# A change to a kernel

A Trainium2 kernel in raw Bass. Each change is traced through the code before it is run; then its result is given, and at the end why.

## The inputs

From the reference program:

~~~python
D_MODEL = 1024
BATCH = 1
SEQ = 512
DEPTH = 1
N_META = 16
BLOCK = 128
LEAD = BLOCK
FOX_HD = 64
FOX_HEADS = D_MODEL // FOX_HD
FOX_W = FOX_HEADS * FOX_HD
RET_HEADS = 4
RET_DK = D_MODEL // (2 * RET_HEADS)
RET_DV = 2 * RET_DK
RET_QK = RET_HEADS * RET_DK
RET_V = RET_HEADS * RET_DV
D_FF = ((8 * D_MODEL // 3 + 127) // 128) * 128
IN_SIZES = (FOX_W, FOX_W, FOX_W, FOX_HEADS, RET_QK, RET_QK, RET_V, RET_V, D_MODEL, D_MODEL)
N_IN = sum(IN_SIZES)
IN_SPLITS = [int(s) for s in np.cumsum(IN_SIZES)[:-1]]
EPS = 1e-6
GN_EPS = 1e-5
ROPE_BASE = 10000.0
FORGET_BIAS_INIT = 3.0
NEG = -1e30
_first_inputs = first_inputs
_narrow_inputs = first_inputs
CHUNK = 64
EPS_2 = 1e-5
N_BRANCH = 2
GMLP_BLOCK = 128
GMLP_WIDTH = 1024
GMLP_GROUPS = 8
GMLP_GDIM = GMLP_WIDTH // GMLP_GROUPS
SSM_INNER = 2 * D_MODEL
SSM_HEAD_DIM = 64
SSM_HEADS = SSM_INNER // SSM_HEAD_DIM
SSM_GROUPS = 4
SSM_HPG = SSM_HEADS // SSM_GROUPS
SSM_STATE = 128
SSM_CONV = 4
SSM_CHUNK = CHUNK
def setup_inputs(seed=0):
    out = dict(first_inputs(seed))
    for name, value in second_inputs(seed + 1).items():
        if name != "x":
            out[name + "_2"] = value
    for name, value in third_inputs(seed + 2).items():
        if name != "x":
            out[name + "_3"] = value
    return out
def setup_inputs(seed=0):
    import zlib
    import numpy as np
    out = dict(_drawn_inputs(seed))
    spreads = {}
    factors = {}
    for name, (base, spread) in spreads.items():
        noise = np.random.default_rng([zlib.crc32(name.encode()), seed]).standard_normal(out[name].shape)
        drawn = base * np.exp(spread * noise) if base else spread * noise
        out[name] = jnp.asarray(drawn.astype(out[name].dtype))
    for name, factor in factors.items():
        out[name] = (out[name] * factor).astype(out[name].dtype)
    return out
~~~

## The kernel

This version passes the check below. Parts that the changes do not touch are left out, as marked.

~~~python
from contextlib import ExitStack
import numpy as np
import concourse.bass as bass
from concourse import mybir
F32 = mybir.dt.float32
ALU = mybir.AluOpType
ACT = mybir.ActivationFunctionType
AX = mybir.AxisListType
P = 128
T = 512
META = 16
TM = T + META
# ... lines 13 to 17 left out
KF = FF // P
WEIGHT_SLOTS = 4
SLOT = 2048
NEG = -1e30
WORK = 35200
SCRATCH = KF * TM
TEMPS = SCRATCH + 4 * TM
H_SUMS = TEMPS + 4 * TM
C_SETS = H_SUMS + KF // 2 * 3 * HALF
# ... lines 27 to 32 stand in the diff
    def __init__(self, handle, start):
        self.h = handle
        self.start = start
    def __call__(self, n):
        assert n > 0
        return self.h, self.start + n
class Semaphores:
    def __init__(self, nc, ctx, count):
        self.free = [[ctx.enter_context(nc.semaphore(f"stage_signal_{i}")), 0] for i in range(count)]
    def take(self, total):
        handle, start = self.free.pop(0)
        self.free.append([handle, start + total])
        return Signal(handle, start)
class Own:
    def __init__(self, sem):
        self.sem, self.n, self.eng = Signal(sem, 0), 0, None
    def of(self, eng):
        self.eng = eng
        return self
# ... lines 52 to 55 left out
    def wait(self, n=None):
        self.eng.wait_ge(*self.sem(self.n if n is None else n))
class Product:
    def __init__(self, stream, weights, kt, slots, columns, width, ksplit=1, depth=None):
        self.stream, self.kt, self.slots, self.columns, self.width, self.ksplit = stream, kt, slots, columns, width, ksplit
# ... lines 61 to 63 left out
        self.first = stream.slots_planned
        self.loads = list(stream.loads)
        self.groups = slots // ksplit
# ... lines 67 to 73 left out
    def slot(self, u):
        s = self.slot_of(u)
        return self.stream.ring[:, s * SLOT:s * SLOT + self.kt * self.width].rearrange("p (k n) -> p k n", n=self.width)
    def send(self, eng, k):
        u = k % WEIGHT_SLOTS
        if self.first + k >= WEIGHT_SLOTS:
            eng.wait_ge(self.stream.used, self.first + k - WEIGHT_SLOTS + 1)
        k0 = (k % self.ksplit) * self.kt
        kt = min(self.kt, self.depth - k0)
        for c0, width, column in self.columns(k // self.ksplit):
# ... lines 84 to 93 left out
    def wait_full(self, pe, k):
        s = self.slot_of(k % WEIGHT_SLOTS)
        pe.wait_ge(self.stream.full[s], self.loads[s] + (k // WEIGHT_SLOTS + 1) * 16 * self.parts)
# ... lines 97 to 104 left out
class WeightStream:
    def __init__(self, nc, ctx):
        self.ring = ctx.enter_context(nc.sbuf_tensor("weight_ring", [P, WEIGHT_SLOTS * SLOT], F32))
        self.full = [ctx.enter_context(nc.semaphore(f"weight_slot_full_{s}")) for s in range(WEIGHT_SLOTS)]
        self.used = ctx.enter_context(nc.semaphore("weight_slots_used"))
# ... lines 110 to 112 left out
        self.at = 0
# ... lines 114 to 122 left out
class Kernel:
    def __init__(self, nc, ctx):
        self.nc, self.ctx = nc, ctx
        self.sems = Semaphores(nc, ctx, 146)
        self.own_act, self.own_dve, self.own_pool = (Own(ctx.enter_context(nc.semaphore(f"own_{name}"))) for name in ("act", "dve", "pool"))
        self.stream = WeightStream(nc, ctx)
        self.ps = ctx.enter_context(nc.psum_tensor("psum", [P, 8 * T], F32))
# ... lines 130 to 134 left out
        self.work = self.sb(ctx, "work", WORK)
        self.x_landed = [self.sems.take(16) for _ in range(KD)]
        self.gain_landed, self.tables_landed, self.constants = self.sems.take(16), self.sems.take(16 * 4), self.sems.take(1)
    def bank(self, b, width=T, rows=P, at=0):
        return self.ps[0:rows, b * T + at:b * T + at + width]
    def wide(self, b, width, rows=P):
        return self.bank(b, rows=rows) if width == T else self.ps[0:rows, b * T:(b + 2) * T].rearrange("p (h n) -> p h n", n=T)[:, :, 0:HALF]
    def sb(self, ctx, name, width, rows=P):
        return ctx.enter_context(self.nc.sbuf_tensor(name, [rows, width], F32))
def split(ap):
    return ap.rearrange("p (h n) -> p h n", n=HALF)
class TileNorm:
    def __init__(self, K, X, U, gain, eps, made, width=T, bank=6):
        self.K, self.X, self.U, self.gain, self.eps, self.made, self.width, self.first_bank = K, X, U, gain, eps, made, width, bank
# ... lines 149 to 152 left out
    def take_signals(self):
        take = self.K.sems.take
# ... lines 155 to 162 left out
    def u(self, c):
        return self.U[:, c * TM:c * TM + self.width]
# ... lines 165 to 172 left out
    def tile_act(self, act, c):
        act.wait_ge(*self.made(c + 1))
        act.activation(self.u(c), self.x(c), ACT.Copy, scale=self.gain(c)).then_inc(self.unscaled.h, 1)
# ... lines 176 to 195 left out
        K, own = self.K, self.K.own_act.of(act)
        r = self.r() if self.width == T else split(self.r())
        act.wait_ge(*self.summed(1))
        own(act.activation(r, K.wide(self.first_bank, self.width), ACT.Ln, scale=1.0 / D, bias=K.eps[self.eps][:, :]))
        own.wait()
        act.activation(r, r, ACT.Exp, scale=-0.5).then_inc(self.rooted.h, 1)
class ScaledNorm(TileNorm):
    first_free = None
    def take_signals(self):
        take = self.K.sems.take
# ... lines 206 to 209 left out
    def tile_act(self, act, c):
# ... lines 211 to 214 left out
        act.activation(self.u(c), self.x(c), ACT.Copy, scale=self.gain(c)).then_inc(self.unscaled.h, 1)
# ... lines 216 to 235 left out
class DoubleNorm(ScaledNorm):
# ... lines 237 to 241 left out
    def take_signals(self):
        take = self.K.sems.take
# ... lines 244 to 251 left out
        K = self.K
        gains = K.column["final_norm_w_2"], K.column["norm1_g_3"]
        dve.tensor_tensor(K.gains[:, :], *(K.vectors[:, at:at + KD] for at in gains), ALU.mult).then_inc(self.gained.h, 1)
    def tile_act(self, act, c):
# ... lines 256 to 262 left out
        act.activation(self.u(c), self.x(c), ACT.Copy, scale=self.K.gains[:, c:c + 1]).then_inc(self.unscaled.h, 1)
# ... lines 264 to 275 left out
    def late_sum_pe(self, pe):
        for c in (KD - 2, KD - 1):
            pe.wait_ge(*self.squared(c + 1))
            first = self.sum_of(pe, 6, self.square(c), start=False, stop=c == KD - 1)
            second = self.sum_of(pe, 7, self.second_square(c), start=False, stop=c == KD - 1)
        first.then_inc(self.summed.h, 1)
        second.then_inc(self.summed.h, 1)
    def root_act(self, act):
        K, own, r, second = self.K, self.K.own_act.of(act), self.first_r, self.second_r
        act.wait_ge(*self.summed(1))
        own(act.activation(r, K.bank(6), ACT.Ln, scale=1.0 / D, bias=K.eps[self.eps][:, :]))
        own.wait()
        act.activation(second, r, ACT.Exp, scale=-1.0).then_inc(self.rooted.h, 1)
# ... lines 289 to 291 left out
        own(act.activation(second, second, ACT.Ln, scale=1.0 / D, bias=K.eps[self.second_eps][:, :]))
        own.wait()
        act.activation(second, second, ACT.Exp, scale=-0.5).then_inc(self.rooted.h, 1)
    def scale_dve(self, dve, done):
        K, own, first, second = self.K, self.K.own_dve.of(dve), self.first_r, self.second_r
        dve.wait_ge(*self.rooted(1))
        dve.wait_ge(*self.summed(2))
        dve.tensor_tensor(second, second, K.bank(7), ALU.mult).then_inc(self.weighed.h, 1)
        dve.wait_ge(*self.rooted(3))
        own(dve.tensor_tensor(second, second, first, ALU.mult))
        own.wait()
        self.scale_tiles_dve(dve, second, done)
# ... lines 304 to 307 left out
class FeedForward:
    BANK = {1: 6, 2: 0, 6: 1, 3: 2, 4: 3, 5: 4, 7: 5}
    UP_ORDER, DOWN_ORDER = (1, 2, 3, 6, 5, 7, 4), (1, 2, 6, 5, 7, 3, 4)
    def __init__(self, K, X, U, up, down, norm, width=T, conv=None, out=None):
        self.K, self.X, self.U, self.up, self.down, self.norm, self.width, self.conv, self.out = K, X, U, up, down, norm, width, conv, out
        self.next = self.follower = self.tables = None
        self.H = width // 2
        take, n = K.sems.take, up.groups
        self.jobs = n - 1 + down.groups
        self.passed, self.half_sums, self.weight_sums = take(KD - 1), take(4), take(n - 1 + down.slots)
        self.one, self.three, self.five, self.copied = (take(self.jobs) for _ in range(4))
# ... lines 319 to 324 stand in the diff
        return self.two(self.K.work, WORK, first, second)
    def work(self, at, width=None):
        return self.K.work[:, at:at + (self.H if width is None else width)]
    def hidden(self, a, part=None):
        at = a * self.width
        return self.work(at, self.width) if part is None else self.work(at + part * self.H)
    def c_at(self, j, i=0, k=0):
        return C_SETS + (j % 2) * 4 * self.H + (2 * i + k) * self.H
    def u_at(self, n):
        return U_PARTS + {2: 0, 4: 1, 3: 2}[n] * self.H
    def m1(self):
        return self.work(U_PARTS + 3 * self.H)
# ... lines 337 to 340 left out
    def banks(self, m, n):
        at = self.BANK[m] * T
        if n == m:
            return self.K.ps[:, at:at + self.H]
        assert self.BANK[n] == self.BANK[m] + 1
        return self.K.ps[:, at:at + 2 * T].rearrange("p (h n) -> p h n", n=T)[:, :, 0:self.H]
    def twice(self, ap):
        return ap.unsqueeze(1).to_broadcast([P, 2, self.H])
    def sync(self, sp):
        K = self.K
# ... lines 351 to 354 left out
        if self.out is not None:
            written = K.sems.take(16 * KD)
# ... lines 357 to 360 left out
    def weights_of(self, plan, k):
        pairs = min(plan.kt, plan.depth - (k % plan.ksplit) * plan.kt) // 2
        n = k - 1 if plan is self.up else self.up.slots - 1 + k
        return n, pairs
    def sum_at(self, n, i):
        return W_SUMS + (n % 2) * 12 * P + i * 4 * P
    def sums_pool(self, pool, plan, k):
        K, own = self.K, self.K.own_pool.of(pool)
        n, pairs = self.weights_of(plan, k)
        at = plan.slot_of(k) * SLOT
        a = K.stream.ring[:, at:at + pairs * 4 * P].rearrange("p (q j i n) -> p q j i n", j=2, i=2, n=P)
        a11, a12, a21, a22 = (a[:, :, j, i, :] for i in range(2) for j in range(2))
        s1, s2, s4 = (by(self.work(self.sum_at(n, i), pairs * P), P) for i in range(3))
        plan.wait_full(pool, k)
        if n > 1:
            pool.wait_ge(K.stream.used, self.up.first + n)
        own(pool.tensor_tensor(s1, a21, a22, ALU.add))
        own.wait()
        own(pool.tensor_tensor(s2, s1, a11, ALU.subtract))
# ... lines 380 to 385 stand in the diff
        t1, t2, t4 = (self.hidden_sum(i, p) for i in range(3))
        pool.wait_ge(*self.products(2 * p + 2))
        own(pool.tensor_tensor(t1, b12, b11, ALU.subtract))
        own.wait()
        own(pool.tensor_tensor(t2, b22, t1, ALU.subtract))
        pool.tensor_tensor(b12, b22, b12, ALU.subtract)
        own.wait()
        pool.tensor_tensor(t4, b21, t2, ALU.subtract).then_inc(self.hidden_sums.h, 1)
    def hidden_sum(self, i, p):
        return self.work(H_SUMS + (i * (KF // 2) + p) * self.H)
# ... lines 396 to 403 stand in the diff
                self.hidden_sums_pool(pool, KF // 2 - 2 + k // 2)
    def first_bank(self, ct):
        return 4 + ct if self.width == T else 4 - 2 * ct
    def first_pe(self, pe):
        K, norm, up = self.K, self.norm, self.up
        up.wait_full(pe, 0)
        if self.width == T:
            pe.wait_ge(*norm.made(6))
        for ct in range(2):
            for kt in range(KD):
                if ct == 0:
                    pe.wait_ge(*norm.unscaled(kt + 1))
                w, flags = up.slot(0)[:, kt, ct * P:(ct + 1) * P], dict(start=kt == 0, stop=kt == KD - 1)
# ... lines 417 to 425 left out
    def strassen_pe(self, pe, plan, k, j, order, right):
        K, up = self.K, plan is self.up
        n, pairs = self.weights_of(plan, k)
        first, last_part = k % plan.ksplit == 0, k % plan.ksplit == plan.ksplit - 1
        a = plan.slot(k % WEIGHT_SLOTS)
        def left(m, p):
            if m in (3, 5, 6):
                at = self.sum_at(n, {5: 0, 6: 1, 3: 2}[m]) + p * P
                return self.work(at, P)
# ... lines 435 to 442 stand in the diff
                summed = True
                pe.wait_ge(*self.weight_sums(n + 1))
            for p in range(pairs):
                last = pe.matmul(K.ps[:, self.BANK[m] * T:self.BANK[m] * T + self.H], left(m, p), right(pe, m, p),
                                 start=first and p == 0, stop=last_part and p == pairs - 1)
# ... lines 448 to 453 stand in the diff
            if m == 3:
                pe.wait_ge(*self.read_first(2))
        elif m == 1:
            pe.wait_ge(*self.copied(j))
        elif m in (2, 6):
            pe.wait_ge(*self.read_three(j))
        elif m in (5, 7):
            pe.wait_ge(*self.read_five(j))
        else:
            pe.wait_ge(*(self.made(2 * pairs) if pairs > 0 else self.read_all(j)))
# ... lines 464 to 468 left out
        kt, part = {1: (0, 0), 2: (1, 0), 3: (1, 1), 7: (0, 1)}[m]
# ... lines 470 to 481 left out
        kt, half = {1: (0, 0), 2: (1, 0), 3: (1, 1), 7: (0, 1)}[m]
        return self.hidden(2 * p + kt, half)
    def tensor(self, pe):
        up, down = self.up, self.down
        self.first_pe(pe)
        for g in range(1, up.groups):
            self.strassen_pe(pe, up, g, g - 1, self.UP_ORDER, lambda pe, m, p: self.up_right(pe, g, m, p))
        for c in range(down.groups):
            for part in range(down.ksplit):
                self.strassen_pe(pe, down, c * down.ksplit + part, up.groups - 1 + c, self.DOWN_ORDER,
                                 lambda pe, m, p: self.down_right(pe, c, part, m, p))
    def scalar(self, act):
# ... lines 494 to 496 left out
        for g in range(self.up.groups):
# ... lines 498 to 500 left out
        self.silu_act(act, self.up.groups - 1)
        if self.next:
            self.next.prime_act(act)
        for c in range(self.down.groups):
            if self.next and c:
                self.next.tile_act(act, 2 * c - 2)
                self.next.tile_act(act, 2 * c - 1)
            self.copy_act(act, self.up.groups - 1 + c)
        if self.next:
# ... lines 510 to 515 stand in the diff
        act.activation(self.m1(), self.banks(1, 1), ACT.Copy).then_inc(self.copied.h, 1)
    def silu_act(self, act, g):
        gate = self.acc(0) if self.conv else self.work(self.c_at(g), self.width)
        act.wait_ge(*(self.opened(g + 1) if self.conv or g == 0 else self.read_all(g)))
        act.activation(gate, gate, ACT.Silu).then_inc(self.silus.h, 1)
    def vector(self, dve):
        up, down = self.up, self.down
        self.first_dve(dve)
        for g in range(1, up.groups):
            j = g - 1
# ... lines 526 to 531 stand in the diff
            dve.wait_ge(*up.done(g))
            dve.tensor_tensor(self.temps(self.c_at(g, 0, 1), self.c_at(g, 1, 0)), self.temps(self.u_at(4), self.u_at(3)),
                              self.banks(3, 4), ALU.add).then_inc(self.read_all.h, 1)
            if self.conv:
                dve.wait_ge(*self.read_all(g))
                self.convolve_dve(dve, g)
        self.product_dve(dve, up.groups - 1)
        if self.next:
            self.next.prepare_dve(dve)
        for c in range(down.groups):
# ... lines 542 to 545 left out
            self.down_dve(dve, up.groups - 1 + c, c)
    def first_dve(self, dve):
        K, norm = self.K, self.norm
        dve.wait_ge(*norm.rooted(1))
        for c in range(KD):
            dve.wait_ge(*(self.passed(c + 1) if c < KD - 1 else self.up.done(0)))
            dve.tensor_tensor(norm.u(c), norm.u(c), norm.r(), ALU.mult).then_inc(norm.scaled.h, 1)
        for i in range(2):
            raw = self.in_bank(self.work(self.c_at(0, i), self.width))
            dve.tensor_tensor(raw, K.wide(self.first_bank(i), self.width), self.in_bank(norm.r()), ALU.mult).then_inc(self.read_first.h, 1)
        if not self.conv:
            dve.wait_ge(*self.read_first(2))
            dve.sem_inc(self.opened.h, 1)
        u = self.U[:, 0:KD * TM].rearrange("p (q j n) -> p q j n", j=2, n=TM)
        b11, b12, b21, b22 = (u[:, :, j, k * self.H:(k + 1) * self.H] for j in range(2) for k in range(2))
        t1, t2, t4 = (by(self.work(U_SUMS + i * KD // 2 * self.H, KD // 2 * self.H), self.H) for i in range(3))
        dve.wait_ge(*norm.scaled(KD))
        dve.tensor_tensor(t1, b12, b11, ALU.subtract).then_inc(self.half_sums.h, 1)
        dve.wait_ge(*self.half_sums(1))
        dve.tensor_tensor(t2, b22, t1, ALU.subtract).then_inc(self.half_sums.h, 1)
# ... lines 566 to 577 stand in the diff
        dve.wait_ge(*self.read_three(j + 1))
        dve.wait_ge(*self.five(j + 1))
        own(dve.tensor_tensor(self.temps(self.u_at(4), self.u_at(3)), self.twice(self.work(self.u_at(2))), self.banks(5, 7), ALU.add))
        own.wait()
        dve.tensor_tensor(self.work(at), self.work(self.u_at(3)), self.banks(5, 5), ALU.add).then_inc(self.read_five.h, 1)
    def product_dve(self, dve, g):
        dve.wait_ge(*self.silus(g + 1))
        if self.conv:
            self.K.own_dve.wait(self.convolved)
            a, b = self.acc(0), self.acc(1)
        else:
            dve.wait_ge(*(self.read_all(g) if g else self.read_first(2)))
            a, b = self.work(self.c_at(g), self.width), self.work(self.c_at(g, 1), self.width)
        dve.tensor_tensor(self.hidden(g), a, b, ALU.mult).then_inc(self.products.h, 1)
    def convolve_dve(self, dve, g):
        K, own = self.K, self.K.own_dve.of(dve)
# ... lines 594 to 600 left out
        dve.wait_ge(*(self.read_all(g) if g else self.read_first(2)))
        before = [own(dve.tensor_scalar(acc[ct], raw[ct], weight[ct][0], vector(K, name_b)(channel[ct]), ALU.mult, ALU.add))
                  for ct in range(2)]
# ... lines 604 to 617 left out
    def down_dve(self, dve, j, c):
        own, at, up = self.K.own_dve.of(dve), 2 * c * TM, self.up.groups
# ... lines 620 to 622 left out
        dve.wait_ge(*(self.products(up) if c == 0 else self.made(2 * c)))
# ... lines 624 to 631 left out
        self.add_half(dve, other_tokens, self.banks(3, 4)).then_inc(self.made.h, 2)
# ... lines 633 to 636 left out
        self.buf, self.width, self.top = buf, width, 0
    def put(self, width):
        at = self.top
# ... lines 640 to 642 left out
    def __call__(self, at, width, rows=slice(0, P)):
        return self.buf[rows, at:at + width]
    def blocks(self, at, count, stride, width, rows=slice(0, P)):
# ... lines 646 to 649 left out
    def two(self, first, second, count, stride, width, rows=slice(0, P)):
        return self.strided(first, (stride, count), (second - first, 2), (1, width), rows=rows)
def by(ap, n):
    return ap.rearrange("p (x n) -> p x n", n=n)
# ... lines 654 to 659 left out
class Halves:
    H = T // 2
    def __init__(self, buf, pitch, start, stride, work, sums):
        self.buf, self.pitch, self.start, self.stride, self.work, self.sums = buf, pitch, start, stride, work, sums
    def tile(self, c, part):
        at = self.start + c * self.stride + part * self.H
# ... lines 666 to 669 left out
        at = self.sums(i, p)
        return self.work[:, at:at + count * self.H]
    def right(self, m, p):
        if m in (4, 5, 6):
            return self.sum({5: 0, 6: 1, 4: 2}[m], p)
        kt, part = {1: (0, 0), 2: (1, 0), 3: (1, 1), 7: (0, 1)}[m]
        return self.tile(2 * p + kt, part)
    def first_sums(self, eng, own, p, count):
        b11, b12, b21, b22 = (self.tiles(p, count, j, part) for j in range(2) for part in range(2))
        t1, t2, t4 = (by(self.sum(i, p, count), self.H) for i in range(3))
# ... lines 680 to 684 left out
    def last_sum(self, eng, p, count):
        b12, b22 = self.tiles(p, count, 0, 1), self.tiles(p, count, 1, 1)
        return eng.tensor_tensor(b12, b22, b12, ALU.subtract)
class ApartHalves(Halves):
    def right(self, m, p):
        return self.sum(3, p) if m == 7 else super().right(m, p)
    def last_sum(self, eng, p, count):
        b12, b22 = self.tiles(p, count, 0, 1), self.tiles(p, count, 1, 1)
        return eng.tensor_tensor(by(self.sum(3, p, count), self.H), b22, b12, ALU.subtract)
class Sevens:
    H = T // 2
    ORDER = (1, 2, 6, 5, 7, 3, 4)
    PLACE = {1: (0, 0), 2: (1, 0), 6: (1, 1), 5: (2, 0), 7: (2, 1), 3: (3, 0), 4: (3, 1)}
    def __init__(self, K, plans, banks, sums_at, parts_at, made=None, after=None, by_token=(), made_before=0):
        self.K, self.banks, self.sums_at, self.parts_at, self.made, self.made_before = K, banks, sums_at, parts_at, made, made_before
        self.after, self.by_token = after, by_token
        self.slots = [(plan, k) for plan in plans for k in range(plan.slots // (2 if plan in by_token else 1))]
        self.jobs = [(plan, c) for plan in plans for c in range(plan.groups)]
        take, n = K.sems.take, len(self.jobs)
        self.weight_sums = take(len(self.slots))
        self.one, self.copied, self.three, self.read_three, self.five, self.read_five = (take(n) for _ in range(6))
        self.results = n - plans[-1].groups if made else n
        self.read_all = take(self.results)
# ... lines 708 to 710 left out
    def slot(self, plan, k):
        return self.slots.index((plan, k))
# ... lines 713 to 716 left out
    def twice(self, ap):
        return ap.unsqueeze(1).to_broadcast([P, 2, self.H])
# ... lines 719 to 728 left out
    def sums_pool(self, pool, n, before_last=lambda: None):
        K, own = self.K, self.K.own_pool.of(pool)
# ... lines 731 to 734 left out
        at, pairs = plan.slot_of(k) * SLOT, plan.kt // 2
        a = K.stream.ring[:, at:at + pairs * 4 * P].rearrange("p (q j i n) -> p q j i n", j=2, i=2, n=P)
        a11, a12, a21, a22 = (a[:, :, j, i, :] for i in range(2) for j in range(2))
        s1, s2, s4 = (by(K.work[:, self.weight_sum(n, i):self.weight_sum(n, i) + pairs * P], P) for i in range(3))
# ... lines 739 to 747 left out
        pool.tensor_tensor(s4, a12, s2, ALU.subtract).then_inc(self.weight_sums.h, 1)
    def token_parts(self, n):
        plan, k = self.slots[n]
        (a11, a12), (a21, a22) = ([plan.slot((2 * k + i) % WEIGHT_SLOTS).rearrange("p (x q j) n -> p x q j n", q=2, j=2)[:, :, :, j, :]
                                   for j in range(2)] for i in range(2))
        s1, s2, s4, s3 = [bass.AP(self.K.work, first, [[WORK, P], [second - first, 2], [256, 2], [1, 256]]) for first, second in self.sums_at[n]] + (
            [a21] if len(self.sums_at[n]) == 3 else [])
        return a11, a12, a21, a22, s1, s2, s3, s4
    def token_sums_pool(self, pool, n):
        own = self.K.own_pool.of(pool)
        plan, k = self.slots[n]
        a11, _, a21, a22, s1, s2, _, _ = self.token_parts(n)
# ... lines 760 to 764 left out
        pool.tensor_tensor(s2, s1, a11, ALU.subtract).then_inc(self.weight_sums.h, 1)
    def last_token_sums_pool(self, pool, n):
        a11, a12, a21, _, _, s2, s3, s4 = self.token_parts(n)
        pool.wait_ge(*self.weight_sums(n + 1))
        pool.tensor_tensor(s3, a11, a21, ALU.subtract).then_inc(self.token_sums.h, 1)
        pool.tensor_tensor(s4, a12, s2, ALU.subtract).then_inc(self.token_sums.h, 1)
# ... lines 771 to 777 left out
        i, kt = {1: (0, 0), 2: (0, 1), 4: (1, 1), 7: (1, 0)}[m]
        return plan.slot((2 * k + i) % WEIGHT_SLOTS)[:, 2 * p + kt, 0:256]
    def token_job_pe(self, pe, j, source, ready):
        plan, c = self.jobs[j]
        k, t = c // 2, c % 2
        n, pairs = self.slot(plan, k), plan.kt // 2
        for i in range(2):
            plan.wait_full(pe, 2 * k + i)
        for m, p in [(m, p) for m in self.ORDER for p in range(pairs)]:
# ... lines 787 to 795 left out
            if p == pairs - 1 and m in (1, 6, 7):
                last.then_inc({1: self.one, 6: self.three, 7: self.five}[m].h, 1)
# ... lines 798 to 800 left out
    def left(self, plan, k, n, m, p):
        if m in (3, 5, 6):
            at = self.weight_sum(n, {5: 0, 6: 1, 3: 2}[m]) + p * P
            return self.K.work[:, at:at + P]
        i, kt = {1: (0, 0), 2: (0, 1), 4: (1, 1), 7: (1, 0)}[m]
        return plan.slot(k % WEIGHT_SLOTS)[:, 2 * p + kt, i * P:(i + 1) * P]
    def job_pe(self, pe, j, source, ready, by_pair=False):
        K = self.K
# ... lines 809 to 812 left out
        for part in range(plan.ksplit):
            k = c * plan.ksplit + part
            n, pairs = self.slot(plan, k), plan.kt // 2
            first, last_part = part == 0, part == plan.ksplit - 1
            plan.wait_full(pe, k)
            for m, p in ([(m, p) for p in range(pairs) for m in self.ORDER] if by_pair else [(m, p) for m in self.ORDER for p in range(pairs)]):
# ... lines 819 to 825 left out
                if p == pairs - 1 and last_part and m in (1, 6, 7):
                    last.then_inc({1: self.one, 6: self.three, 7: self.five}[m].h, 1)
# ... lines 828 to 830 left out
    def bank_free_pe(self, pe, j, m):
        if j == 0:
            self.after.bank_free_pe(pe, len(self.after.jobs), m)
        elif m == 1:
            pe.wait_ge(*self.copied(j))
# ... lines 836 to 839 left out
        elif m == 3:
            pe.wait_ge(*(self.read_all(j) if j <= self.results else self.made(self.made_before + 2 * (j - self.results))))
# ... lines 842 to 846 left out
    def one_act(self, act, j):
# ... lines 848 to 851 left out
        act.wait_ge(*self.one(j + 1))
        act.activation(self.part(0), self.half_bank(1), ACT.Copy).then_inc(self.copied.h, 1)
    def three_dve(self, dve, j, c11):
        dve.wait_ge(*self.copied(j + 1))
# ... lines 856 to 862 left out
    def three_into_dve(self, dve, j, c11):
        dve.wait_ge(*self.copied(j + 1))
# ... lines 865 to 868 left out
        own = self.K.own_dve.of(dve)
# ... lines 870 to 874 left out
    def all_into_dve(self, dve, j, others):
        dve.wait_ge(*self.read_five(j + 1))
        dve.wait_ge(*self.done(j))
        dve.tensor_tensor(others, self.two(*self.parts_at[2:]), self.bank(3), ALU.add).then_inc(self.read_all.h, 1)
    def held_dve(self, dve, j):
        p = self.parts_at
        dve.wait_ge(*self.copied(j + 1))
        dve.wait_ge(*self.three(j + 1))
        dve.tensor_tensor(self.two(p[1], p[0]), self.twice(self.part(0)), self.bank(1), ALU.add).then_inc(self.read_three.h, 1)
    def held_five_dve(self, dve, j):
        own, p = self.K.own_dve.of(dve), self.parts_at
# ... lines 886 to 890 left out
    def held_all_dve(self, dve, j):
        dve.wait_ge(*self.read_five(j + 1))
        dve.wait_ge(*self.done(j))
        dve.tensor_tensor(self.two(*self.parts_at[2:]), self.two(*self.parts_at[2:]), self.bank(3), ALU.add).then_inc(self.read_all.h, 1)
    def multiply_dve(self, dve, j, at):
        p, H = self.parts_at, self.H
# ... lines 897 to 901 left out
        own, first, H = self.K.own_dve.of(dve), tile * TM, self.H
# ... lines 903 to 920 left out
HALF_BANK = 256
# ... lines 922 to 927 left out
class FirstMixer:
    def __init__(self, K, d, tables, X, U, plans, scratch, norm):
        self.K, self.d, self.tables, self.X, self.U, self.plans, self.scratch, self.norm = K, d, tables, X, U, plans, scratch, norm
# ... lines 931 to 937 left out
        work, at = K.work, lambda start: lambda i, p: start + i * 2 * T + p * HALF_BANK
# ... lines 939 to 946 left out
        A = self.A = Arena(self.K.work, WORK)
# ... lines 948 to 951 left out
        self.cos, self.sin, self.t1 = A.put(TM), A.put(TM), A.put(TM)
# ... lines 953 to 964 left out
        self.fz, self.fm, self.fa, self.one, self.cmask = (self.rv + i * TM for i in range(5))
# ... lines 966 to 978 left out
        K = self.K
# ... lines 980 to 991 left out
        A, S, tb = self.A, self.s, self.tables
# ... lines 993 to 996 left out
        for at, name, width in ((self.cos, "rope_cos", TM), (self.sin, "rope_sin", TM), (self.own_block, "own_block", T)):
            sp.dma_start(A(at, width), tb[name]).then_inc(S["loaded"].h, 16)
    def sync(self, sp):
        A, S, tb = self.A, self.s, self.tables
# ... lines 1001 to 1039 left out
        A, S, U = self.A, self.s, self.U
# ... lines 1041 to 1061 left out
        own, side, outs = self.K.own_pool.of(pool), self.side, self.outs
# ... lines 1063 to 1095 left out
        A, S = self.A, self.s
# ... lines 1097 to 1103 left out
        S = self.s
# ... lines 1105 to 1120 left out
        K, plan = self.K, self.plans["fox_f"]
        plan.wait_full(pe, 0)
        for kt in range(KD):
# ... lines 1124 to 1132 left out
        K, A, S = self.K, self.A, self.s
# ... lines 1134 to 1136 left out
        pe.matmul(K.bank(2, rows=NSA_HEADS), A(self.bucket, NSA_HEADS, rows), A(self.hot + part * T, T, rows), start=True, stop=True)\
          .then_inc(S["line_made"].h, 1)
    def bias_line_dve(self, dve, part):
        K, A, S = self.K, self.A, self.s
# ... lines 1141 to 1143 left out
        K, A, S = self.K, self.A, self.s
# ... lines 1145 to 1158 left out
        K, S, U, plan = self.K, self.s, self.U, self.plans["fox_k"]
# ... lines 1160 to 1166 left out
        for kt in range(KD):
# ... lines 1168 to 1181 left out
        K, S = self.K, self.s
# ... lines 1183 to 1189 left out
        K, A, S = self.K, self.A, self.s
# ... lines 1191 to 1196 left out
        S = self.s
# ... lines 1198 to 1204 left out
        for at, _ in enumerate(self.early.job_pe(pe, j, self.u_early, ready if j == 0 else lambda pe, m, p: None)):
# ... lines 1206 to 1216 left out
        K, A, S, plan = self.K, self.A, self.s, self.plans["fox_v"]
# ... lines 1218 to 1240 left out
    def pair_bank(self, p):
        return self.K.bank(3 + p % 2)
    def attention_pe(self, pe, side):
        K, A, S = self.K, self.A, self.s
# ... lines 1245 to 1279 left out
    def weigh_heads_pe(self, pe, first):
        A, S = self.A, self.s
# ... lines 1282 to 1285 left out
        for u in (first, first + 2):
            i = self.units()[u][2]
            for t in range(i + 1):
                for h in range(2):
                    last = pe.matmul(self.pair_bank(pair)[half(h), i * P:(i + 1) * P], A(self.v + t * D + (2 * pair + h) * 64, 64),
                                     A(self.pts[(u + h) % 4] + t * P, P), start=u % PAIR_UNITS == 0 and t == 0, stop=False,
                                     skip_group_check=True)
        last.then_inc(S["weighed"].h, 1)
    def scores_pe(self, pe, s):
        K, A, S = self.K, self.A, self.s
        p, _, i = self.units()[s]
        width = (i + 1) * P
# ... lines 1298 to 1307 left out
        K, A, S = self.K, self.A, self.s
# ... lines 1309 to 1317 left out
        K, A, S = self.K, self.A, self.s
# ... lines 1319 to 1322 left out
        A, S = self.A, self.s
# ... lines 1324 to 1330 left out
        K, A, S = self.K, self.A, self.s
# ... lines 1332 to 1348 left out
    def ends(self, tiles, share, late=0):
        out, spent = [], 0
        for name, at, weight in tiles:
# ... lines 1352 to 1360 left out
    def place(self, name, at=0):
# ... lines 1362 to 1840 left out
    def rope_dve(self, dve, own, name, h):
# ... lines 1842 to 1844 left out
        t1, cos, sin = A(self.t1, w), A(self.cos, w), A(self.sin, w)
# ... lines 1846 to 1960 left out
class SecondMixer:
# ... lines 1962 to 1965 left out
    def __init__(self, K, d, tables, X, U, plans, sums, norm):
# ... lines 1967 to 1973 left out
        banks, parts = (7, 2, 0, 1), [self.u_sums + 6 * T + i * HALF_BANK for i in range(4)]
# ... lines 1975 to 2280 left out
    def gpsimd(self, pool):
# ... lines 2282 to 2288 left out
        G, E = self.side, self.early
# ... lines 2290 to 2360 left out
    def scalar(self, act):
# ... lines 2362 to 2376 left out
        G, E = self.side, self.early
# ... lines 2378 to 2652 left out
    def side_dve(self, dve, own, kind, j):
        G, B = self.side, self.K.bank
# ... lines 2655 to 2827 left out
HEAD = 64
# ... lines 2829 to 2841 left out
class ThirdMixer:
# ... lines 2843 to 2917 left out
    def take_scan_signals(self):
        K = self.K
        self.z = {name: K.sems.take(n) for name, n in dict(
            g2_landed=16, be_ready=4, v_turned=4, v_copied=4, bca_turned=4, bca_copied=4, scb=4, scb_masked=4, st_masked=4, ab_copied=4, rk_masked=4, scc=4, scc_masked=4,
            inv1=4, w0=4, w0_copied=4, l1=4, l1_copied=4, l2=4, l2_copied=4, l2_grown=4, l3=4, l3_copied=4, l3_grown=4, l4=4, l4_grown=4,
            m1=4, m1_copied=4, x16=4, m2=4, m2_grown=4, m3=4, m3_copied=4, x32=4, m4=4, m4_grown=4, gu=4, gu_copied=4,
# ... lines 2924 to 3245 left out
    def weigh_four_pe(self, pe, units, four):
# ... lines 3247 to 3253 left out
        for tile in range(2):
            i, _, _, g, br = units[4 * four + tile]
            for t in range(i + 1):
                for u in (4 * four + tile, 4 * four + 2 + tile):
                    last = pe.matmul(self.y_half(i, g, units[u][2]), A(self.vv + t * 2 * P + br * P + g * HEAD, HEAD),
                                     A(self.pts[u % 5] + t * P, P), start=four % 8 == 0 and t == 0, stop=br == 1 and t == i,
                                     skip_group_check=True)
# ... lines 3261 to 3549 left out
    def scale_compressed_dve(self, dve, own):
        A, S = self.A, self.s
        rows = slice(0, 2 * CMP)
        x, twice, ms = A(self.kx, HEAD, rows), A(self.kx + HEAD, 2 * HEAD, rows), A(self.kms, 1, rows)
# ... lines 3554 to 3656 left out
    def pairs(self):
# ... lines 3658 to 3708 left out
    def scan_pe(self, pe):
# ... lines 3710 to 3842 left out
        for t in N:
# ... lines 3844 to 3847 left out
            for h, c, e in self.pairs():
                at = (b + 1 + h) * T + c * P
                right = A.strided(self.v + t * T + (h * NT + c) * CHUNK, (self.an - self.v, 2), (1, CHUNK), rows=half(e))
# ... lines 3851 to 4415 left out
~~~

## The check

Each version is built for the chip and then run in the instruction-level simulator with its race detector on. The run must end, and the outputs must be finite and agree with the reference within bounds. A version can fail by a data race, a semaphore race, a deadlock, NaN or inf, wrong values, a read of memory that it has not written, or a refusal by the build. The simulator fills memory that was never written with NaN and refuses most reads of bytes that still belong to an earlier tile.

## Change 1, to the kernel above

~~~diff
--- before.py
+++ after.py
@@ -27,6 +27,7 @@
 W_SUMS = 26880
 U_SUMS = W_SUMS + 24 * P
 U_PARTS = U_SUMS + KD // 2 * 3 * HALF
+PAIR = SCRATCH
 def cols(buf, start, width, rows=P, row0=0):
     return buf[row0:row0 + rows, start:start + width]
 class Signal:
@@ -319,6 +320,27 @@
         self.read_three, self.read_five, self.read_all, self.read_first = take(self.jobs), take(self.jobs), take(n - 1), take(2)
         self.opened, self.silus, self.products, self.hidden_sums = take(n if conv else 1), take(n), take(n), take(KF // 2)
         self.made = take(KD)
+        self.pairs = [g for g in range(2, n - 1, 2)]
+        self.pair_rights, self.pair_lefts, self.pair_copied = take(4), take(len(self.pairs)), take(len(self.pairs))
+        self.h = self.H // 2
+    def paired(self, g):
+        return 2 <= g < 2 + 2 * len(self.pairs)
+    def pair_right(self, i, q=None):
+        at, h = PAIR + 2 * i * self.h, self.h
+        return by(self.work(at, 2 * h), h) if q is None else self.work(at + q * h, h)
+    def pair_left(self, i, q=None):
+        at = PAIR + 6 * self.h + 2 * i * P
+        return by(self.work(at, 2 * P), P) if q is None else self.work(at + q * P, P)
+    def pair_at(self, n):
+        return PAIR + 6 * self.h + 8 * P + {"A": 0, "B": 2, 2: 4, 4: 5, 3: 6, 1: 7}[n] * self.h
+    def pair_bank(self, m):
+        h = self.h
+        at = {1: 6 * T, 2: 6 * T + h, 6: 6 * T + 2 * h, 5: 7 * T, 7: 7 * T + h, 3: 2 * T + self.H, 4: 3 * T + self.H}[m]
+        return self.K.ps[:, at:at + h]
+    def pair_temps(self, first, second):
+        return bass.AP(self.K.work, first, [[WORK, P], [second - first, 2], [1, self.h]])
+    def pair_twice(self, n):
+        return self.work(self.pair_at(n), self.h).unsqueeze(1).to_broadcast([P, 2, self.h])
     def two(self, buf, pitch, first, second):
         return bass.AP(buf, first, [[pitch, P], [second - first, 2], [1, self.H]])
     def temps(self, first, second):
@@ -380,6 +402,20 @@
         pool.tensor_tensor(a21, a11, a21, ALU.subtract)
         own.wait()
         pool.tensor_tensor(s4, a12, s2, ALU.subtract).then_inc(self.weight_sums.h, 1)
+    def pair_sums_pool(self, pool, g):
+        K, own, up = self.K, self.K.own_pool.of(pool), self.up
+        a11, a12 = (up.slot(g % WEIGHT_SLOTS)[:, 4 * q:4 * q + 3:2, 0:P] for q in range(2))
+        a21, a22 = (up.slot((g + 1) % WEIGHT_SLOTS)[:, 4 * q:4 * q + 3:2, 0:P] for q in range(2))
+        s1, s2, s4, s3 = (self.pair_left(i) for i in range(4))
+        up.wait_full(pool, g + 1)
+        if g == 2:
+            pool.wait_ge(*self.read_first(2))
+        own(pool.tensor_tensor(s1, a21, a22, ALU.add))
+        own.wait()
+        own(pool.tensor_tensor(s2, s1, a11, ALU.subtract))
+        pool.tensor_tensor(s3, a11, a21, ALU.subtract)
+        own.wait()
+        pool.tensor_tensor(s4, a12, s2, ALU.subtract).then_inc(self.pair_lefts.h, 1)
     def hidden_sums_pool(self, pool, p):
         own = self.K.own_pool.of(pool)
         (b11, b12), (b21, b22) = ([self.hidden(2 * p + j, k) for k in range(2)] for j in range(2))
@@ -396,8 +432,10 @@
     def gpsimd(self, pool):
         for g in range(1, self.up.groups):
             self.sums_pool(pool, self.up, g)
-            if g >= 4 and g % 2 == 0:
-                self.hidden_sums_pool(pool, g // 2 - 2)
+            if g in self.pairs:
+                self.pair_sums_pool(pool, g)
+            if g >= 5 and g % 2:
+                self.hidden_sums_pool(pool, (g - 1) // 2 - 2)
         for k in range(self.down.slots):
             self.sums_pool(pool, self.down, k)
             if k in (0, 2):
@@ -435,8 +473,12 @@
             i, kt = {1: (0, 0), 2: (0, 1), 4: (1, 1), 7: (1, 0)}[m]
             return a[:, 2 * p + kt, i * P:(i + 1) * P]
         plan.wait_full(pe, k)
+        if up and k in self.pairs:
+            self.pair_pe(pe, k, j)
         summed = False
         for m in order:
+            if m == 1 and up and self.paired(k):
+                continue
             if first:
                 self.bank_free_pe(pe, j, m)
             if m > 2 and not summed:
@@ -448,6 +490,28 @@
             if last_part and m in (1, 6, 7):
                 last.then_inc({1: self.one, 6: self.three, 7: self.five}[m].h, 1)
         last.then_inc(K.stream.used, 1)
+    def pair_pe(self, pe, g, j):
+        up, H, h = self.up, self.H, self.h
+        top, bottom = up.slot(g % WEIGHT_SLOTS), up.slot((g + 1) % WEIGHT_SLOTS)
+        def left(m, q):
+            if m in (3, 5, 6, 7):
+                return self.pair_left({5: 0, 6: 1, 3: 2, 7: 3}[m], q)
+            slot, kt = {1: (top, 2 * q), 2: (top, 4 + 2 * q), 4: (bottom, 4 + 2 * q)}[m]
+            return slot[:, kt, 0:P]
+        def right(m, q):
+            if m in (4, 5, 6):
+                return self.pair_right({5: 0, 6: 1, 4: 2}[m], q)
+            kt, at = {1: (2 * q, 0), 2: (4 + 2 * q, 0), 3: (4 + 2 * q, h), 7: (2 * q, h)}[m]
+            return self.norm.u(kt)[:, at:at + h]
+        up.wait_full(pe, g + 1)
+        pe.wait_ge(*self.copied(j))
+        pe.wait_ge(*self.pair_rights(4))
+        pe.wait_ge(*self.pair_lefts(self.pairs.index(g) + 1))
+        for m in (1, 2, 6, 5, 7, 3, 4):
+            for q in range(2):
+                last = pe.matmul(self.pair_bank(m), left(m, q), right(m, q), start=q == 0, stop=q == 1, skip_group_check=True)
+            if m in (6, 4):
+                last.then_inc(self.one.h, 1)
     def bank_free_pe(self, pe, j, m):
         pairs = j - self.up.groups + 1
         if j == 0:
@@ -510,6 +574,14 @@
             self.next.tile_act(act, KD - 2)
             self.next.tile_act(act, KD - 1)
     def copy_act(self, act, j):
+        if j + 1 in self.pairs:
+            if j > 1:
+                act.wait_ge(*self.copied(j))
+            act.wait_ge(*self.one(j + 1))
+            act.activation(self.work(self.pair_at(1), self.h), self.pair_bank(1), ACT.Copy).then_inc(self.pair_copied.h, 1)
+            return
+        if j < self.up.groups - 1 and self.paired(j + 1):
+            return
         if j:
             act.wait_ge(*self.read_three(j))
         act.wait_ge(*self.one(j + 1))
@@ -526,6 +598,8 @@
             if j:
                 dve.wait_ge(*self.products(j))
                 dve.wait_ge(*self.read_five(j))
+            if g in self.pairs:
+                self.pair_dve(dve, g)
             self.three_dve(dve, j, self.c_at(g))
             self.product_dve(dve, g - 1)
             self.five_dve(dve, j, self.c_at(g, 1, 1))
@@ -566,12 +640,40 @@
         dve.tensor_tensor(b12, b22, b12, ALU.subtract).then_inc(self.half_sums.h, 1)
         dve.wait_ge(*self.half_sums(2))
         dve.tensor_tensor(t4, b21, t2, ALU.subtract).then_inc(self.half_sums.h, 1)
+        even, h = u[:, :, 0, :], self.h
+        b11, b12, b21, b22 = (even[:, 2 * k:2 * k + 2, i * h:(i + 1) * h] for k in range(2) for i in range(2))
+        t1, t2, t4 = (self.pair_right(i) for i in range(3))
+        dve.tensor_tensor(t1, b12, b11, ALU.subtract).then_inc(self.pair_rights.h, 1)
+        dve.wait_ge(*self.pair_rights(1))
+        dve.tensor_tensor(t2, b22, t1, ALU.subtract).then_inc(self.pair_rights.h, 1)
+        dve.wait_ge(*self.pair_rights(2))
+        dve.tensor_tensor(t4, b21, t2, ALU.subtract).then_inc(self.pair_rights.h, 1)
+        dve.wait_ge(*self.one(1))
+        dve.tensor_tensor(b12, b22, b12, ALU.subtract).then_inc(self.pair_rights.h, 1)
         if self.conv:
             self.convolve_dve(dve, 0)
+    def pair_dve(self, dve, g):
+        K, own, at, h = self.K, self.K.own_dve.of(dve), self.pair_at, self.h
+        dve.wait_ge(*self.pair_copied(self.pairs.index(g) + 1))
+        own(dve.tensor_tensor(self.pair_temps(at("A"), at(2)), self.pair_twice(1), by(K.ps[:, 6 * T + h:6 * T + 3 * h], h), ALU.add))
+        dve.wait_ge(*self.one(g + 1))
+        own.wait()
+        own(dve.tensor_tensor(self.pair_temps(at(4), at(3)), self.pair_twice(2), by(K.ps[:, 7 * T:7 * T + 2 * h], h), ALU.add))
+        own.wait()
+        own(dve.tensor_tensor(self.work(at("B") + h, h), self.work(at(3), h), self.pair_bank(5), ALU.add))
+        own.wait()
+        late = K.ps[:, 2 * T:4 * T].rearrange("p (b n) -> p b n", n=T)[:, :, self.H:self.H + h]
+        dve.tensor_tensor(self.pair_temps(at("A") + h, at("B")), self.pair_temps(at(4), at(3)), late, ALU.add)\
+           .then_inc(self.copied.h, 2)
+    def first_product(self, j):
+        g = j + 1
+        if j < self.up.groups - 1 and self.paired(g):
+            return self.work(self.pair_at("A" if g in self.pairs else "B"))
+        return self.m1()
     def three_dve(self, dve, j, at):
         dve.wait_ge(*self.copied(j + 1))
         dve.wait_ge(*self.three(j + 1))
-        dve.tensor_tensor(self.temps(at, self.u_at(2)), self.twice(self.m1()), self.banks(2, 6), ALU.add)\
+        dve.tensor_tensor(self.temps(at, self.u_at(2)), self.twice(self.first_product(j)), self.banks(2, 6), ALU.add)\
            .then_inc(self.read_three.h, 1)
     def five_dve(self, dve, j, at):
         own = self.K.own_dve.of(dve)
~~~

### Trace

1. Hunks in order.
 - Constant `PAIR = SCRATCH`, a base in `work`.
 - `FeedForward.__init__`: list `self.pairs`, signals `pair_rights` (4), `pair_lefts`, `pair_copied`, and address helpers. `pair_bank` puts products in PSUM banks 6, 7, 2 and 3.
 - `pair_sums_pool`: Pool sums over two weight slots.
 - `gpsimd`: calls it and moves `hidden_sums_pool` to odd g.
 - `strassen_pe`: calls `pair_pe` and skips m = 1 for paired groups.
 - `pair_pe`: fourteen matmuls, two increments of `one`.
 - `copy_act`: pair branch and early return.
 - `vector`: calls `pair_dve`.
 - `first_dve`: four right-hand sums, the last in place in U. `pair_dve` and `first_product` are new.
 - `three_dve`: reads `first_product(j)` instead of `m1()`.

2. Sizes. D_FF = 2816, so KF = 22, and `hidden(g)` gives up.groups = 22. `pairs` = 2, 4, ..., 20 (10 entries), and `paired` holds for 2..21. SCRATCH = 22*528 = 11616. With width 528, H = 264 and h = 132, so the pair area takes 14*132 + 1024 = 2872 columns and ends at 14488. H_SUMS is 15840, so it is not reached. The area does run into TEMPS (13728). The lines placing `acc` and `norm.r()` are left out, so their overlap cannot be settled.

3. Is the algebra right? Left: `4*q:4*q+3:2` gives k-tiles 0,2 and 4,6, columns 0:P, rows of groups g (top) and g+1 (bottom). Right: tiles 2q and 4+2q, halves 0 and h. The sums are s1 = a21+a22, s2 = s1-a11, s3 = a11-a21, s4 = a12-s2; t1 = b12-b11, t2 = b22-t1, t3 = b22-b12 in place, t4 = b21-t2. `pair_dve` forms A = M1+M2, U2 = M1+M6, U4 = U2+M5, U3 = U2+M7, B+h = U3+M5, A+h = U4+M3 and B = U3+M4. With this sign of t4 that is the Winograd form. `sums_pool` rewrites only the ring's columns P:2P of even tiles, which the pair never reads. Values agree.

4. Is the in-place t3 safe? It rewrites tiles 0 and 2, columns h:2h, which job 0's m = 1 reads. `dve.wait_ge(*self.one(1))` covers that read, since PE matmuls complete in program order. Does that wait cycle? Job 0's m = 1 comes first in `UP_ORDER`; the printed DVE increments of `read_first` and `half_sums` precede the wait. Some j == 0 and `up_right` wait lines are left out; no cycle shows.

5. Semaphore totals. `one`: job 0 gives 1. At g = 2 (j = 1), `pair_pe` raises it to 2 after m = 6 and to 3 after m = 4; `copy_act` waits one(2) and `pair_dve` one(3). At g = 4 it reaches 4 and 5; at g = 20, 20 and 21. The up stage ends at 21, as before. `copied`: 1 from ACT, then +2 from each pair, also 21. Job 21 on ACT is the first down copy: `j < up.groups - 1` is 21 < 21, false, so it takes the old path. The new signals receive 4, 10 and 10.

6. Reuse of pair operands. At g = 4, `sums_pool` waits for `used` at first + 3, so groups 0 to 2, and hence `pair_pe(2)`, are complete before Pool rewrites `pair_left`. At g = 2 there is `read_first(2)`. `pair_at(1)` at j = 3 waits copied(3), raised by the last op of `pair_dve(2)`, after its reader. `pair_pe(g)` needs slot g+1, whose load needs only group g-3 used, so the ring does not lock.

7. Banks 6 and 7. ACT's read of bank 6 follows one(j+1), raised after m = 6, the last write there. DVE's bank 7 read follows one(g+1). Rewriting bank 6 at g = 4 waits `copied(j)` = copied(3), after the DVE reads. Each accumulation group closes (`stop=q == 1`) before another starts in its bank, so clearing the bank's written-bits loses nothing. These banks close.

8. Banks 2 and 3: what frees them for `pair_pe`? m = 3 writes `2 * T + self.H` and m = 4 writes `3 * T + self.H`. Group g-1's products 3 and 4 sit in the same banks at columns 0:H, and DVE reads them with `self.banks(3, 4), ALU.add).then_inc(self.read_all.h, 1)`, after `up.done(g-1)`. Ordinary m = 3 and 4 wait through `bank_free_pe`: `self.read_all(j)`. `pair_pe` never calls it. Its waits are `wait_full`, `copied(j)`, `pair_rights(4)` and `pair_lefts(...)`.

9. Does one of those imply read_all(j)? Take g = 4, j = 3. copied(3) was raised by `pair_dve(2)`, before DVE's work for group 3. pair_lefts(2) comes from Pool, which waited on `used` up to group 2, full slots, its own sums and, at g = 2, `read_first(2)`. pair_rights(4) is from the beginning. PE ends group 3 and runs on into m = 3 of the pair, while DVE's read of banks 2 and 3 for group 3 starts from the same completion of group 3. Nothing orders them. At g = 2, copied(1) is job 0's ACT copy, again before read_all(1). At g = 20 it is the same. Bytes are disjoint (H onward against 0:H), but the Trainium skill's PSUM page says two engines touching one bank and quadrant at once collide, even at disjoint columns.

10. The other side: DVE's `late` read takes banks 2 and 3, columns H:H+h, and raises `copied` by 2. PE goes from `pair_pe(g)` straight into m = 2 and m = 3 of group g. m = 2 waits `read_three(j)`, m = 3 waits `read_all(j)`; both belong to the job before. The wait `copied(j)` for m = 1 is skipped by `continue`. So PE may write bank 2 while DVE still reads M3 there. After one(g+1), DVE has two further ops before `late`, and PE has only the m = 2 matmuls before m = 3. This pair is unordered too.

11. Remaining: `hidden_sums_pool` at g = 5 takes p = 0, at g = 21 p = 8; the down loop starts at KF//2 - 2 = 9, so all 11 are covered. New operands are legal: Pool touches SBUF only, and each DVE op has at most one PSUM input.

12. Weighing: algebra, counts and slot reuse hold. The placement of `acc` remains unseen. The fault met first is the unguarded sharing of banks 2 and 3 between `pair_pe` and DVE, present for every pair on both sides. A detector that knows banks should report it as a PSUM conflict before values matter; only a purely byte-wise test would let it by. The forecast is a data race.

Verdict before the run: it fails with a data race (chance of passing: 17 in 100).

### Result

The version failed with a data race.

~~~text
PsumBankConflict: PSUM bank conflict (core 0): PE WRITE(psum) and the earlier DVE READ(psum) both use PSUM bank 2, partitions 0-31, and nothing orders them: the earlier instruction is DVE instruction #30 and engine PE is only synchronized with DVE instructions through #25.
Prior Instruction I-19216 : DVE TensorTensor wait:S[weight_slots_used]>=2 out=[dt.float32@work_set+25872:[[35200, 128], [1, 528]]] in=[dt.float32@work_set+33384:[[35200, 128], [1, 528]], dt.float32@psum_set+1024:[[4096, 128], [512, 2], [1, 264]]] op=AluOpType.add  update:S[stage_signal_26]++1
Current Instruction I-3671 :  PE Matmult out=[dt.float32@psum_set+1288:[[4096, 128], [1, 132]]] in=[dt.float32@normalized_set+2244:[[4224, 128], [1, 132]], dt.float32@work_set+12920:[[35200, 128], [1, 128]]] start_tensor_calc=True stop_tensor_calc=False tile_size=(128, 128) tile_position=(0, 0) 
~~~

## Trying a fix

Steps 8 to 10 found it. PE's `psum_set+1288` is `2 * T + self.H`, M3 of `pair_pe(2)`; DVE #30 is group 1's `read_all` read at +1024. The repair adds `read_all(j)` before that write, and `copied(k + 1)` before group g's ordinary m = 3.

~~~diff
--- before.py
+++ after.py
@@ -480,4 +480,6 @@
             if m == 1 and up and self.paired(k):
                 continue
+            if m == 3 and up and k in self.pairs:
+                pe.wait_ge(*self.copied(k + 1))
             if first:
                 self.bank_free_pe(pe, j, m)
@@ -509,4 +511,6 @@
         pe.wait_ge(*self.pair_lefts(self.pairs.index(g) + 1))
         for m in (1, 2, 6, 5, 7, 3, 4):
+            if m == 3:
+                pe.wait_ge(*self.read_all(j))
             for q in range(2):
                 last = pe.matmul(self.pair_bank(m), left(m, q), right(m, q), start=q == 0, stop=q == 1, skip_group_check=True)
~~~

`read_all(j)` frees banks 2 and 3 from the previous group; `copied(k + 1)` follows the `late` read, since each pair lifts the count from g - 1 to g + 1. No printed line closes a cycle: `pair_dve(g)` needs only `pair_pe(g)`, ACT's copy and earlier groups. No total changes. The unseen places of `acc` and the tables, which may overlap the pair area up to 14488, are the main risk, so a pass is only somewhat more likely than not. Chance of passing: 62 in 100.

The patched version passed the check.

The patched version passed the check; it was not run on a chip. The patch cures the fault: both waits order real uses of banks 2 and 3. M3 of a pair now waits for the previous group's last read, and the ordinary m = 3 for all of `pair_dve`. No run tested either wait alone.

## Why change 1 failed

Two engines must not use one bank and quadrant at once, so each use of a bank needs an order with the other engine's uses before and after it. Before the change `bank_free_pe` gave this order: m = 3 and m = 4 waited for `read_all(j)`, and the upper columns of those banks held no pair products. `pair_pe` writes M3 and M4 there ahead of those waits, and none of its own waits follows the DVE read that raises `read_all(j)`.

By the Trainium skill's PSUM page a chip does not arbitrate: such overlap raises `PSUM_COLLISION` and can return wrong data. So on a chip the run can end with an error and wrong values.

The trace in hindsight. The forecast of a data race was right. Steps 8 and 9 decided it, and the message shows the g = 2 case, which step 9 named beside its worked g = 4. Step 10's second fault, `late` against the ordinary m = 3 and m = 4, was not shown by a run of its own; the patched version fences it with `copied(k + 1)`. Step 2 left the placement of `acc` and `norm.r()` open on left-out lines; the patched version leaves `PAIR` where it was and passes, so for the check no overlap does damage. Step 12's doubt about a bank-aware check is settled by the message.

To carry over. When a change puts new matmul results into unused columns of a PSUM bank, list every other engine's access to that bank in the same quadrants and find the wait that orders each with the new write, before and after; disjoint columns do not separate them.
